# A change to a kernel

A Trainium2 kernel in Tile. Each change is traced through the code before it is run; then its result is given, and at the end why.

## The inputs

From the reference program:

~~~python
D_MODEL = 1024
BATCH = 1
SEQ = 1024
DEPTH = 1
GLA_HEADS = 4
GLA_DK = 64
GLA_DV = 128
GLA_RANK = 16
GLA_TAU = 16.0
GLA_CHUNK = 64
SGU_GROUPS = 4
SGU_DC = 128
SGU_CHUNK = 128
D_FF = 4 * D_MODEL
EPS = 1e-6
GLA_QK = GLA_HEADS * GLA_DK
GLA_V = GLA_HEADS * GLA_DV
SGU_W = SGU_GROUPS * SGU_DC
D_MIX = GLA_V + SGU_W
IN_SIZES = (GLA_QK, GLA_QK, GLA_V, GLA_V, GLA_RANK, GLA_RANK, SGU_W, SGU_W)
D_IN = GLA_QK * 2 + GLA_V * 2 + GLA_RANK * 2 + SGU_W * 2
SPLIT_POINTS = (GLA_QK, 2 * GLA_QK, 2 * GLA_QK + GLA_V, 2 * GLA_QK + 2 * GLA_V,
                2 * GLA_QK + 2 * GLA_V + GLA_RANK, 2 * GLA_QK + 2 * GLA_V + 2 * GLA_RANK,
                2 * GLA_QK + 2 * GLA_V + 2 * GLA_RANK + SGU_W)
_first_inputs = first_inputs
_narrow_inputs = first_inputs
D_MIX_2 = 2 * D_MODEL
D_SSM = D_MIX_2 // 2
SSM_HEAD_DIM = 64
SSM_HEADS = D_SSM // SSM_HEAD_DIM
SSM_GROUPS = 2
SSM_HEADS_PER_GROUP = SSM_HEADS // SSM_GROUPS
D_STATE = 128
D_CONV = 5
CHUNK = 128
def setup_inputs(seed=0):
    out = dict(first_inputs(seed))
    for name, value in second_inputs(seed + 1).items():
        if name != "x":
            out[name + "_2"] = value
    for name, value in third_inputs(seed + 2).items():
        if name != "x":
            out[name + "_3"] = value
    return out
def setup_inputs(seed=0):
    import zlib
    import numpy as np
    out = dict(_drawn_inputs(seed))
    spreads = {}
    factors = {}
    for name, (base, spread) in spreads.items():
        noise = np.random.default_rng([zlib.crc32(name.encode()), seed]).standard_normal(out[name].shape)
        drawn = base * np.exp(spread * noise) if base else spread * noise
        out[name] = __import__('jax').numpy.asarray(drawn.astype(out[name].dtype))
    for name, factor in factors.items():
        out[name] = (out[name] * factor).astype(out[name].dtype)
    return out
~~~

## The kernel

This version passes the check below. Parts that the changes do not touch are left out, as marked.

~~~python
import math
from contextlib import ExitStack
import numpy as np
import concourse.bass as bass
import concourse.tile as tile
from concourse import mybir
from concourse._compat import with_exitstack
from concourse.masks import make_identity
F32 = mybir.dt.float32
F32R = mybir.dt.float32r
BF16 = mybir.dt.bfloat16
U8 = mybir.dt.uint8
I32 = mybir.dt.int32
AF = mybir.ActivationFunctionType
OP = mybir.AluOpType
AX = mybir.AxisListType
PSUM = bass.MemoryType.PSUM
DRAM = bass.MemoryType.DRAM
S = 1024
NT = 8
ROW_BUFS = 34
PCOLS = {}
_n = 0
for _name, _w in (
    ("nm", 8), ("ba", 4), ("glag", 4), ("sgug", 4), ("nmlp", 8),
    ("leg", 8), ("leb", 8), ("cw2", 60), ("cb2", 12), ("subln", 1),
    ("ln3", 8), ("cw3", 248), ("cb3", 8), ("cng", 8), ("cnb", 8), ("bpw", 8), ("lb", 16),
    ("on", 8), ("peg", 8),
):
    PCOLS[_name] = (_n, _w)
    _n += _w
NPCOL = _n
class Kern:
    def __init__(self, ctx, tc, a):
        self.tc, self.nc, self.a = tc, tc.nc, a
        nc = self.nc
        e = ctx.enter_context
        self.cst = e(tc.tile_pool(name="cst", bufs=1))
        self.big = e(tc.tile_pool(name="big", bufs=2))
        self.rows = e(tc.tile_pool(name="rows", bufs=ROW_BUFS))
        self.sm = e(tc.tile_pool(name="sm", bufs=2))
        self.ps = e(tc.tile_pool(name="ps", bufs=2, space=PSUM))
        self.dr = e(tc.tile_pool(name="dr", bufs=1, space=DRAM))
        c = self.cst
        self.pv = c.tile([128, NPCOL], F32, name="pv")
        nc.sync.dma_start(self.pv, a["params"])
        self.ident = c.tile([128, 128], F32, name="ident")
        make_identity(nc, self.ident)
    def row(self, dt=F32, name="r", shape=(128, 1024)):
        return self.rows.tile(list(shape), dt, name=name, tag="row")
    def mm(self, shape=(128, 1024)):
        return self.ps.tile(list(shape), F32, name="mm", tag="mm")
    def tp(self, shape=(128, 4, 128)):
        return self.ps.tile(list(shape), F32, name="tp", tag="tp")
    def ax(self, shape=(128, 4, 128)):
        return self.ps.tile(list(shape), F32, name="ax", tag="ax")
    def small(self, shape, name, dt=F32, bufs=2):
        return self.sm.tile(list(shape), dt, name=name, tag=name, bufs=bufs)
    def p(self, name, i=0, n=1):
        o, w = PCOLS[name]
        return self.pv[:, o + i:o + i + n]
    def dram(self, name, shape, dt=F32):
        return self.dr.tile(list(shape), dt, name=name, tag=name)
    def bcast_row(self, name, n, off=0, dst=None):
        src = self.a[name]
        if dst is None:
            dst = self.row(name="bc_" + name)[:, :n]
        self.nc.sync.dma_start(dst, bass.AP(tensor=src.tensor, offset=src.offset + off, ap=[[0, 128], [1, n]]))
        return dst
    def weights(self, src, shape):
        nc = self.nc
        raw = self.big.tile([128, 2048], F32, name="wraw", tag="wraw")
        nc.sync.dma_start(raw, src)
        hi = self.big.tile([128, 2048], F32R, name="whi", tag="whi")
        lo = self.big.tile([128, 2048], F32R, name="wlo", tag="wlo")
        for s in (slice(0, 1024), slice(1024, 2048)):
            nc.scalar.copy(hi[:, s], raw[:, s])
            nc.vector.tensor_sub(lo[:, s], raw[:, s], hi[:, s].bitcast(F32))
        v = lambda t: t.rearrange("p (k c) -> p k c", k=shape[0])
        return v(hi), v(lo)
    def mm3(self, out, lhs, rhs, first=True, last=True):
        t = self.nc.tensor
        t.matmul(out, lhs[0], rhs[0], start=first, stop=False)
        t.matmul(out, lhs[0], rhs[1], start=False, stop=False)
        t.matmul(out, lhs[1], rhs[0], start=False, stop=last)
    def proj_t(self, w, j, hT, m=128):
        out = self.mm((m, 1024))
        nk = len(hT)
        for h in range(2):
            for k in range(nk):
                s = slice(h * 512, h * 512 + 512)
                c = slice(j * m, j * m + m)
                self.mm3(out[:, s], (w[0][:, k, c], w[1][:, k, c]), (hT[k][0][:, s], hT[k][1][:, s]),
                         k == 0, k == nk - 1)
        return out
    def proj_n(self, w, hT, toks, n):
        out = self.mm((128, len(toks), n))
        nk = len(hT)
        for i, t in enumerate(toks):
            s = slice(t * 128, t * 128 + 128)
            for k in range(nk):
                self.mm3(out[:, i], (hT[k][0][:, s], hT[k][1][:, s]), (w[0][:, k], w[1][:, k]),
                         k == 0, k == nk - 1)
        return out
    def split(self, src, name="h"):
        hi, lo = self.row(F32R, name + "h"), self.row(F32R, name + "l")
        self.nc.scalar.copy(hi, src)
        self.nc.vector.tensor_sub(lo, src, hi.bitcast(F32))
        return hi, lo
    def rsqrt(self, ssq, shape, scale, eps, name="rs"):
        nc = self.nc
        if len(shape) > 2:
            r = self.row(name=name, shape=[128, 3] + shape[1:])
            v, y, t = r[:, 0], r[:, 1], r[:, 2]
        else:
            v, y, t = (self.small(shape, name + x) for x in "vyt")
        nc.vector.tensor_scalar(v, ssq, scale, eps, op0=OP.mult, op1=OP.add)
        nc.vector.tensor_scalar(y.bitcast(I32), v.bitcast(I32), 1, None, op0=OP.logical_shift_right)
        nc.vector.tensor_scalar(y.bitcast(I32), y.bitcast(I32), -1, 0x5F3759DF, op0=OP.mult, op1=OP.add)
        nc.vector.tensor_scalar(v, v, -0.5, None, op0=OP.mult)
        for _ in range(3):
            nc.vector.tensor_mul(t, y, y)
            nc.vector.tensor_mul(t, t, v)
            nc.vector.scalar_tensor_tensor(y, t, 1.5, y, op0=OP.add, op1=OP.mult)
        return y
    def norm_t(self, X, g, eps, b=None, ln=False, keep=None):
        nc = self.nc
        hT = [(self.row(F32R, "hTh"), self.row(F32R, "hTl")) for _ in range(8)]
        for half in range(2):
            xn = []
            rs = None
            if not ln:
                ssq = self.small([128, 4], "ssq")
                for i in range(4):
                    j = self.row(BF16, "junk")
                    nc.scalar.activation(j, X[half * 4 + i], AF.Square, accum_out=ssq[:, i:i + 1])
                rs = self.rsqrt(ssq, [128, 4], 1.0 / 1024, eps)
            else:
                mv = self.small([128, 4, 2], "mv")
                for i in range(4):
                    st = self.small([128, 2, 6], "bst")
                    for s in range(2):
                        nc.vector.bn_stats(st[:, s], X[half * 4 + i][:, s * 512:s * 512 + 512])
                    nc.vector.bn_aggr(mv[:, i], st)
                rs = self.rsqrt(mv[:, :, 1], [128, 4], 1.0, eps)
            for i in range(4):
                x = X[half * 4 + i]
                y = self.row(name="xn")
                if ln:
                    nc.vector.tensor_scalar(y, x, mv[:, i, 0:1], rs[:, i:i + 1], op0=OP.subtract, op1=OP.mult)
                else:
                    nc.vector.tensor_scalar(y, x, rs[:, i:i + 1], None, op0=OP.mult)
                xn.append(y)
                if keep is not None:
                    keep(half * 4 + i, y)
            for k in range(8):
                p = self.tp()
                for i in range(4):
                    nc.tensor.transpose(p[:, i], xn[i][:, k * 128:k * 128 + 128], self.ident)
                s = slice(half * 512, half * 512 + 512)
                hi, lo = hT[k][0][:, s], hT[k][1][:, s]
                pf = p.rearrange("p a b -> p (a b)")
                gc = self.p(g, k)
                if b is None:
                    nc.scalar.activation(hi, pf, AF.Copy, scale=gc)
                    nc.vector.scalar_tensor_tensor(lo, pf, gc, hi.bitcast(F32), op0=OP.mult, op1=OP.subtract)
                else:
                    f = self.row(name="lnf", shape=(128, 512))
                    nc.scalar.activation(f, pf, AF.Identity, bias=self.p(b, k), scale=gc)
                    nc.scalar.copy(hi, f)
                    nc.vector.tensor_sub(lo, f, hi.bitcast(F32))
        return hT
    def load_rows(self, src):
        X = []
        for t in range(8):
            r = self.row(name="X")
            self.nc.sync.dma_start(r, src[t * 128:t * 128 + 128])
            X.append(r)
        return X
    def out_add(self, X, mixT, wname, g0):
        nc = self.nc
        for g in range(len(mixT) // 4):
            for c in range(2):
                w = self.weights(self.a[wname][g0 + g, c], (4, 512))
                for tpair in range(4):
                    t0 = tpair * 2
                    p = self.proj_n(w, mixT[g * 4:g * 4 + 4], (t0, t0 + 1), 512)
                    for i in range(2):
                        x = X[t0 + i][:, c * 512:c * 512 + 512]
                        nc.vector.tensor_add(x, p[:, i], x)
    def gate2(self, p, out):
        t = self.row(name="gt")
        self.nc.scalar.activation(t, p, AF.Tanh, scale=0.5)
        self.nc.vector.scalar_tensor_tensor(out, t, 1.0, p, op0=OP.add, op1=OP.mult)
def block(f):
    def g(K, X):
        with K.tc.tile_pool(name=f.__name__, bufs=1) as K.blk:
            return f(K, X)
    return g
@block
def block1(K, X):
    nc, a = K.nc, K.a
    hT = K.norm_t(X, "nm", 1e-6)
    mixd = K.dram("mixd1", [8, 128, 1024])
    gated = K.dram("gated1", [4, 128, 1024])
    wsT = K.blk.tile([128, 4, 128], F32, name="wsT")
    nc.sync.dma_start(wsT, a["wsT"])
    bsB = K.blk.tile([128, 4, 128], F32, name="bsB")
# ... lines 209 to 220 left out
        ssq = K.small([128, 8], "ssq8")
        nc.vector.tensor_reduce(ssq, sq, axis=AX.X, op=OP.add)
        rs = K.rsqrt(ssq, [128, 8], 1.0 / 128, 1e-6, "rs8")
# ... lines 224 to 232 left out
    for g in range(4):
        mx = K.row(name="sgu")
        for h in range(2):
            p = K.ax()
            for i in range(4):
                t = h * 4 + i
                nc.tensor.matmul(p[:, i], sv[t // 2][:, t % 2, g * 128:g * 128 + 128], wsT[:, g], start=True, stop=True)
            o = mx[:, h * 512:h * 512 + 512]
            nc.vector.scalar_tensor_tensor(o.rearrange("p (a b) -> p a b", a=4), p, K.p("sgug", g),
                                           bsB[:, g:g + 1].to_broadcast([128, 4, 128]), op0=OP.mult, op1=OP.add)
        nc.gpsimd.tensor_mul(mx, mx, su[g])
        nc.sync.dma_start(mixd[4 + g], mx)
    for g in range(2):
        w = K.weights(a["w_in1"][4 + g], (8, 256))
        for j in range(2):
            p = K.proj_t(w, j, hT)
            r = K.row(name="g1")
            K.gate2(p, r)
            nc.sync.dma_start(gated[2 * g + j], r)
    waf = K.row(name="waf", shape=(128, 8, 32))
    nc.sync.dma_start(waf, a["w_a1"])
    wah, wal = (K.row(F32R, n, (128, 8, 32)) for n in ("wah", "wal"))
    nc.scalar.copy(wah, waf)
    nc.vector.tensor_sub(wal, waf, wah.bitcast(F32))
    p = K.proj_t((wah, wal), 0, hT, 32)
    aT = K.row(name="aT")
    nc.scalar.copy(aT[:32], p)
    w2 = K.blk.tile([32, 4, 128], F32, name="w2a")
    nc.gpsimd.memset(w2, 0.0)
    nc.sync.dma_start(w2[0:16, :, 0:64], a["w_a2f"])
    nc.sync.dma_start(w2[16:32, :, 64:128], a["w_a2b"])
    scm = K.blk.tile([128, 1024], BF16, name="scm")
    nc.gpsimd.memset(scm, 1.0)
    scm3 = scm.rearrange("p (n c) -> p n c", c=64)
    nc.gpsimd.memset(scm3[0:64, :, 0:1], 0.0)
    nc.gpsimd.memset(scm3[64:128, :, 63:64], 0.0)
    C = []
    E1, M1 = [], []
    for h in range(4):
        p = K.mm()
        for s in range(2):
            nc.tensor.matmul(p[:, s * 512:s * 512 + 512], w2[:, h], aT[:32, s * 512:s * 512 + 512], start=True, stop=True)
        e, m = K.row(name="le"), K.row(name="lm")
        nc.scalar.activation(e, p, AF.Abs, bias=K.p("ba", h))
        nc.vector.tensor_scalar(m, p, K.p("ba", h), 0.0, op0=OP.add, op1=OP.min)
        nc.scalar.activation(e, e, AF.Exp, scale=-1.0)
        E1.append(e)
        M1.append(m)
    for h in range(4):
        e, m = E1[h], M1[h]
        nc.scalar.activation(e, e, AF.Ln, bias=1.0)
        nc.vector.tensor_sub(m, m, e)
        c = K.row(name="cum")
        nc.vector.tensor_tensor_scan(c[0:64], scm[0:64], m[0:64], 0.0, op0=OP.mult, op1=OP.add)
        nc.vector.tensor_tensor_scan(c[64:128, ::-1], scm[64:128, ::-1], m[64:128, ::-1], 0.0, op0=OP.mult, op1=OP.add)
        C.append(c)
    KD = [K.row(name="kd") for _ in range(4)]
    QD = [K.row(name="qd") for _ in range(4)]
    for dst, gi, sc in ((KD, 6, 1.0), (QD, 7, 0.125)):
        w = K.weights(a["w_in1"][gi], (8, 256))
        for j in range(2):
            p = K.proj_t(w, j, hT)
            for hh in range(2):
                src = p[64 * hh:64 * hh + 64]
                nc.scalar.activation(dst[2 * j + hh][0:64], src, AF.Copy, scale=sc)
                nc.vector.tensor_scalar(dst[2 * j + hh][64:128], src, sc, None, op0=OP.mult)
    V = [K.row(name="v", shape=(128, 2, 512)) for _ in range(4)]
    for g in range(2):
        w = K.weights(a["w_in1"][8 + g], (8, 256))
        for q in range(2):
            p = K.proj_n(w, hT, range(q * 4, q * 4 + 4), 256)
            for i in range(2):
                nc.scalar.copy(V[q * 2 + i][:, :, g * 256:g * 256 + 256], p[:, 2 * i:2 * i + 2])
    vt = lambda t, h: V[t // 2][:, t % 2, h * 128:h * 128 + 128]
    jp = K.row(name="jp", shape=(128, 128))
    nc.gpsimd.iota(jp, pattern=[[1, 128]], base=0, channel_multiplier=-1, allow_small_or_imprecise_dtypes=True)
    mk = K.blk.tile([128, 2, 128], U8, name="mk1")
    nc.vector.tensor_scalar(mk[:, 0], jp, 0.0, None, op0=OP.is_ge)
    nc.vector.tensor_scalar(mk[:, 1], jp, 0.0, None, op0=OP.is_lt)
    nc.vector.memset(mk[0:64, 0, 64:128], 0)
    nc.vector.memset(mk[64:128, 1, 0:64], 0)
    hg = K.small([128, 4], "hglag", bufs=1)
    nc.vector.tensor_scalar(hg, K.p("glag", 0, 4), 0.5, None, op0=OP.mult)
    for h in range(4):
        c = C[h]
        c3 = c.rearrange("p (n c) -> p n c", c=64)
        cm, cl, dec = (K.small([128, 16], n) for n in ("cm", "cl", "dec"))
        nc.vector.tensor_copy(cm[0:64], c3[0:64, :, 32])
        nc.vector.tensor_copy(cm[64:128], c3[64:128, :, 31])
        nc.vector.tensor_copy(cl[0:64], c3[0:64, :, 63])
        nc.vector.tensor_copy(cl[64:128], c3[64:128, :, 0])
        nc.scalar.activation(dec, cl, AF.Exp, scale=1.0 / 16)
        v3 = lambda t: t.rearrange("p (n c) -> p n c", c=64)
        d, dl = K.row(name="d"), K.row(name="dl")
        nc.vector.tensor_tensor(v3(d), c3, cm[:, :, None].to_broadcast([128, 16, 64]), op=OP.subtract)
        nc.gpsimd.tensor_tensor(v3(dl), c3, cl[:, :, None].to_broadcast([128, 16, 64]), op=OP.subtract)
        qi, ki, qb, kl = (K.row(name=n) for n in ("qi", "ki", "qb", "kl"))
        nc.scalar.activation(qi, d, AF.Exp, scale=1.0 / 16)
        nc.vector.tensor_mul(qi, qi, QD[h])
        nc.scalar.activation(ki, d, AF.Exp, scale=-1.0 / 16)
        nc.vector.tensor_mul(ki, ki, KD[h])
        nc.scalar.activation(qb, c, AF.Exp, scale=1.0 / 16)
        nc.gpsimd.tensor_mul(qb, qb, QD[h])
        nc.scalar.activation(kl, dl, AF.Exp, scale=-1.0 / 16)
        nc.vector.tensor_mul(kl, kl, KD[h])
        AT = K.row(name="AT", shape=(128, 8, 128))
        nc.gpsimd.memset(AT, 0.0)
        for half in range(2):
            for dr in range(2):
                p = K.ax()
                for i in range(4):
                    s = slice((half * 4 + i) * 128, (half * 4 + i) * 128 + 128)
                    pr = slice(64 * dr, 64 * dr + 64)
                    nc.tensor.matmul(p[:, i], ki[pr, s], qi[pr, s], start=True, stop=True)
                nc.vector.copy_predicated(AT[:, half * 4:half * 4 + 4], mk[:, dr:dr + 1].to_broadcast([128, 4, 128]), p)
        kn = K.row(name="kn", shape=(128, 8, 128))
        for half in range(2):
            p = K.tp()
            for i in range(4):
                t = half * 4 + i
                nc.tensor.transpose(p[:, i], kl[:, t * 128:t * 128 + 128], K.ident)
            nc.scalar.copy(kn[:, half * 4:half * 4 + 4], p)
        kv = [K.row(name="kv", shape=(128, 8, 128)) for _ in range(2)]
        for q in range(2):
            for u in range(2):
                p = K.ax()
                pr = slice(64 * u, 64 * u + 64)
                for i in range(4):
                    t = q * 4 + i
                    nc.tensor.matmul(p[:, i], kn[pr, t], vt(t, h)[pr], start=True, stop=True)
                nc.scalar.copy(kv[q][:, u::2], p)
        Si = [K.row(name="Si", shape=(128, 8, 128)) for _ in range(2)]
        at = lambda L, n: L[n // 8][:, n % 8]
        nc.gpsimd.memset(at(Si, 0)[0:64], 0.0)
        nc.gpsimd.memset(at(Si, 15)[64:128], 0.0)
        for n in range(15):
            f, b = slice(0, 64), slice(64, 128)
            m = 15 - n
            nc.vector.scalar_tensor_tensor(at(Si, n + 1)[f], at(Si, n)[f], dec[f, n:n + 1], at(kv, n)[f], op0=OP.mult, op1=OP.add)
            nc.vector.scalar_tensor_tensor(at(Si, m - 1)[b], at(Si, m)[b], dec[b, m:m + 1], at(kv, m)[b], op0=OP.mult, op1=OP.add)
        on = K.row(name="on", shape=(128, 8, 128))
        for half in range(2):
            p = K.ax()
            for i in range(4):
                t = half * 4 + i
                nc.tensor.matmul(p[:, i], AT[:, t], vt(t, h), start=True, stop=False, skip_group_check=True)
                for u in range(2):
                    n = 2 * t + u
                    nc.tensor.matmul(p[64 * u:64 * u + 64, i], qb[:, n * 64:n * 64 + 64], at(Si, n), start=False, stop=True, skip_group_check=True)
            nc.scalar.copy(on[:, half * 4:half * 4 + 4], p)
        sq = K.row(name="osq", shape=(128, 8, 128))
        nc.gpsimd.tensor_mul(sq, on, on)
        ssq = K.small([128, 8], "ssq8")
        nc.vector.tensor_reduce(ssq, sq, axis=AX.X, op=OP.add)
        rs = K.rsqrt(ssq, [128, 8], 1.0 / 128, 1e-6, "rs8")
        nc.vector.tensor_tensor(on, on, rs[:, :, None].to_broadcast([128, 8, 128]), op=OP.mult)
        gt = K.row(name="gl")
        nc.sync.dma_start(gt, gated[h])
        mx = K.row(name="mxg")
        for half in range(2):
            p = K.tp()
            for i in range(4):
                nc.tensor.transpose(p[:, i], on[:, half * 4 + i], K.ident)
            s = slice(half * 512, half * 512 + 512)
            nc.vector.scalar_tensor_tensor(mx[:, s], p.rearrange("p a b -> p (a b)"), hg[:, h:h + 1], gt[:, s], op0=OP.mult, op1=OP.mult)
        nc.sync.dma_start(mixd[h], mx)
    X = K.load_rows(a["x"])
    for part in (1, 0):
        mixT = []
        for k in range(4):
            r = K.row(name="mixr")
            nc.sync.dma_start(r, mixd[part * 4 + k])
            mixT.append(K.split(r, "mx"))
        K.out_add(X, mixT, "w_out1", part)
    K.dbg("x_mix", X)
    hT = K.norm_t(X, "nmlp", 1e-6)
    for g in range(8):
        h1 = []
        for u in range(2):
            w = K.weights(a["w_mlp1"][2 * g + u], (8, 256))
            for j in range(2):
                p = K.proj_t(w, j, hT)
                r, s = K.row(name="mr"), K.row(name="ms")
                hi, lo = K.row(F32R, "m1h"), K.row(F32R, "m1l")
                nc.scalar.activation(r, p, AF.Relu)
                nc.vector.scalar_tensor_tensor(s, p, 0.0, r, op0=OP.max, op1=OP.mult)
                nc.scalar.activation(hi, r, AF.Square)
                nc.vector.tensor_sub(lo, s, hi.bitcast(F32))
                h1.append((hi, lo))
        K.out_add(X, h1, "w_mlp2", g)
    K.dbg("x_mlp", X)
    gB = K.bcast_row("final_norm_g", 1024)
    for half in range(2):
        ssq = K.small([128, 4], "ssq")
        for i in range(4):
            j = K.row(BF16, "junk")
            nc.scalar.activation(j, X[half * 4 + i], AF.Square, accum_out=ssq[:, i:i + 1])
        rs = K.rsqrt(ssq, [128, 4], 1.0 / 1024, 1e-6)
        for i in range(4):
            x = X[half * 4 + i]
            nc.vector.scalar_tensor_tensor(x, x, rs[:, i:i + 1], gB, op0=OP.mult, op1=OP.mult)
    return X
ALPHA = 2.0 ** 0.25
LAM_INIT = 0.8 - 0.6 * math.exp(0.0)
def ln_rows(K, X, g, b, eps):
    nc = K.nc
    for half in range(2):
        mv = K.small([128, 4, 2], "mv")
        for i in range(4):
            st = K.small([128, 2, 6], "bst")
            for s in range(2):
                nc.vector.bn_stats(st[:, s], X[half * 4 + i][:, s * 512:s * 512 + 512])
            nc.vector.bn_aggr(mv[:, i], st)
        rs = K.rsqrt(mv[:, :, 1], [128, 4], 1.0, eps)
        for i in range(4):
            x = X[half * 4 + i]
            nc.vector.tensor_scalar(x, x, mv[:, i, 0:1], rs[:, i:i + 1], op0=OP.subtract, op1=OP.mult)
            nc.gpsimd.tensor_mul(x, x, g)
            nc.vector.tensor_add(x, x, b)
def quad_rsqrt(K, sq, ones, scale, eps):
    p = K.ax((128, 2, 128))
    for hf in range(2):
        for j in range(4):
            t = hf * 4 + j
            K.nc.tensor.matmul(p[32 * j:32 * j + 32, hf], ones[:, 0:32], sq[:, t * 128:t * 128 + 128], start=True, stop=True)
    return K.rsqrt(p, [128, 2, 128], scale, eps, "rsq")
def spread(K, rs, x, out):
    for hf in range(2):
        p = K.tp()
        for j in range(4):
            K.nc.tensor.matmul(p[:, j], K.ident[:, 32 * j:32 * j + 1].to_broadcast([128, 128]), rs[:, hf], start=True, stop=True)
        s = slice(hf * 512, hf * 512 + 512)
        K.nc.vector.tensor_tensor(out[:, s], p.rearrange("p a b -> p (a b)"), x[:, s], op=OP.mult)
@block
def block2(K, X):
# ... lines 468 to 471 left out
    nc.gpsimd.tensor_scalar(bA, bA, ALPHA, None, op0=OP.mult)
    def keep(t, y):
        nc.gpsimd.tensor_mul(X[t], y, gA)
        nc.gpsimd.tensor_add(X[t], X[t], bA)
        nc.sync.dma_start(hd[t], X[t])
    hT = K.norm_t(X, "leg", 1e-5, b="leb", ln=True, keep=keep)
    xd = K.dram("xd", [8, 128, 1024])
    cwh = K.blk.tile([128, 72], F32, name="cwh")
# ... lines 480 to 482 left out
    BN = [K.row(name="BN", shape=(128, 4, 2, 128)) for _ in range(2)]
# ... lines 484 to 519 left out
    sb = lambda n: K.blk.tile([128, 8, 32], F32, name=n)
# ... lines 521 to 531 left out
    pb = K.blk.tile([128, 32 + 32 + 16], F32, name="pb")
# ... lines 533 to 539 left out
    nc.scalar.activation(u, u, AF.Exp, scale=-1.0)
# ... lines 541 to 556 left out
    tri = K.blk.tile([128, 2, 128], F32, name="tri")
    nc.vector.tensor_scalar(tri[:, 0], jp, 0.0, None, op0=OP.is_ge)
    nc.vector.tensor_scalar(tri[:, 1], jp, 0.0, None, op0=OP.is_le)
    ones = K.blk.tile([128, 128], F32, name="ones")
# ... lines 561 to 602 left out
    vd = K.dram("vd", [8, 128, 8, 128])
    qd, kd, gd = (K.dram(n, [8, 128, 1024]) for n in ("qd", "kd", "gd"))
    mixd = K.dram("mixd2", [16, 128, 1024])
    def z_group(g):
        w = K.weights(a["w_z"][g], (8, 256))
        for q in range(2):
            p = K.proj_n(w, hT, range(q * 4, q * 4 + 4), 256)
            r = K.row(name="z", shape=(128, 4, 256))
            K.gate2(p.rearrange("p a b -> p (a b)"), r.rearrange("p a b -> p (a b)"))
            nc.sync.dma_start(zd[q * 4:q * 4 + 4].rearrange("t p c -> p t c")[:, :, g * 256:g * 256 + 256], r)
    def qkvg_group(g):
        for name, dst in (("w_q", qd), ("w_k", kd), ("w_g", gd)):
# ... lines 615 to 633 left out
    ssg = K.blk.tile([128, 1024], F32, name="ssg")
    K.bcast_row("ssm_norm_g", 1024, dst=ssg)
    nc.gpsimd.tensor_scalar(ssg, ssg, 0.5, None, op0=OP.mult)
    def ssd_chunk(c):
# ... lines 638 to 648 left out
        for d in range(2):
            for g in range(2):
                R = K.row(name="R", shape=(128, 8, 128))
# ... lines 652 to 681 left out
        ssq = K.small([128, 2], "ssq2")
# ... lines 683 to 685 left out
        rs = K.rsqrt(ssq, [128, 2], 0.25 / 512, 1e-5, "rs2")
# ... lines 687 to 704 left out
    lam = K.blk.tile([128, 2], F32, name="lam")
# ... lines 706 to 708 left out
    nlam = K.blk.tile([128, 1], F32, name="nlam")
    nc.vector.scalar_tensor_tensor(nlam, lam[:, 1:2], -LAM_INIT, lam[:, 0:1], op0=OP.add, op1=OP.subtract)
    sg = K.blk.tile([128, 1], F32, name="sgl")
    nc.vector.tensor_scalar(sg, K.p("subln"), 0.5 * (1.0 - LAM_INIT), None, op0=OP.mult)
    dist = K.blk.tile([128, 1920], mybir.dt.float16, name="dist")
# ... lines 714 to 718 left out
    for h in range(8):
        slope = 2.0 ** -(h + 1)
        Q, KH, KL = [], [], []
# ... lines 722 to 739 left out
        gt = K.row(name="ga")
        nc.sync.dma_start(gt, gd[h])
        oT = K.row(name="oT")
        for qp in range(4):
            wh = K.big.tile([128, 8, 256], F32R, name="wTh", tag="whi")
            wl = K.big.tile([128, 8, 256], F32R, name="wTl", tag="wlo")
            for u in range(2):
                qt = 2 * qp + u
                E = []
# ... lines 749 to 782 left out
        rs = quad_rsqrt(K, sq, ones, 1.0 / 128, 1e-5)
        mx = K.row(name="mxa")
        spread(K, rs, oT, mx)
        nc.vector.scalar_tensor_tensor(mx, mx, sg, gt, op0=OP.mult, op1=OP.mult)
        nc.sync.dma_start(mixd[8 + h], mx)
    X = []
    for t in range(8):
        r = K.row(name="X")
        nc.sync.dma_start(r, hd[t])
        X.append(r)
    for part in range(4):
        mixT = []
        for k in range(4):
            r = K.row(name="mixr")
            nc.sync.dma_start(r, mixd[part * 4 + k])
            mixT.append(K.split(r, "mx"))
        K.out_add(X, mixT, "w_out2", part)
    gB, bB = K.bcast_row("ln_g2", 1024), K.bcast_row("ln_b2", 1024)
    ln_rows(K, X, gB, bB, 1e-5)
    return X
@block
def block3(K, X):
    nc, a = K.nc, K.a
    xd = K.dram("xd3", [8, 128, 1024])
    for t in range(8):
        nc.sync.dma_start(xd[t], X[t])
    hT = K.norm_t(X, "ln3", 1e-6)
    yd, cgd, hgd = (K.dram(n, [8, 128, 1024]) for n in ("yd3", "cgd3", "hgd3"))
    mixd = K.dram("mixd3", [8, 128, 1024])
    lbt = K.blk.tile([128, 4, 8], F32, name="lbt")
# ... lines 813 to 821 left out
    ong = K.blk.tile([128, 8], F32, name="ong")
    nc.vector.tensor_scalar(ong, K.p("on", 0, 8), 0.25, None, op0=OP.mult)
    ctr = K.blk.tile([128, 128], F32, name="ctr")
    nc.vector.tensor_scalar(ctr, K.ident, 1.0 / 128, None, op0=OP.subtract)
    ones = K.blk.tile([128, 32], F32, name="ones3")
    nc.gpsimd.memset(ones, 1.0)
    lvm = K.blk.tile([128, 6, 512], U8, name="lvm")
# ... lines 829 to 837 left out
    def conv_block(j):
# ... lines 839 to 846 left out
        nc.scalar.activation(y, v, AF.Identity, scale=wc(30), bias=K.p("cb3", j))
# ... lines 848 to 856 left out
        rs = quad_rsqrt(K, sq, ones, 1.0 / 128, 1e-6)
        spread(K, rs, y, y)
        nc.scalar.activation(y, y, AF.Identity, scale=K.p("cng", j), bias=K.p("cnb", j))
        nc.scalar.activation(sq, y, AF.Tanh, scale=0.5)
        nc.vector.scalar_tensor_tensor(y, sq, 1.0, y, op0=OP.add, op1=OP.mult)
        nc.sync.dma_start(yd[j], y)
    def gate_group(name, g, dst):
        w = K.weights(a[name][g], (8, 256))
        for j in range(2):
            p = K.proj_t(w, j, hT)
            r = K.row(name="g3")
            K.gate2(p, r)
            nc.sync.dma_start(dst[2 * g + j], r)
    def hgrn_v(g):
        w = K.weights(a["w_hi"][g], (8, 256))
        V = [K.row(name="v3", shape=(128, 4, 2, 128)) for _ in range(2)]
        for q in range(2):
            p = K.proj_n(w, hT, range(q * 4, q * 4 + 4), 256)
            nc.scalar.copy(V[q].rearrange("p a b c -> p (a b c)"), p.rearrange("p a b -> p (a b)"))
        return V
    def hgrn(h, V):
        vt = lambda t: V[t // 4][:, t % 4, h % 2]
# ... lines 879 to 885 left out
        nc.scalar.activation(k, p, AF.Sigmoid, scale=-1.0)
        nc.vector.tensor_scalar(F, F, oml[:, h:h + 1], lb[:, h:h + 1], op0=OP.mult, op1=OP.add)
        nc.vector.tensor_scalar(k, k, oml[:, h:h + 1], None, op0=OP.mult)
        AT = K.row(name="AT3", shape=(128, 8, 128))
        for half in range(2):
# ... lines 891 to 917 left out
        kn = K.row(name="kn3", shape=(128, 8, 128))
        for half in range(2):
# ... lines 920 to 925 left out
        for qq in range(2):
# ... lines 927 to 936 left out
        on = K.row(name="on3", shape=(128, 8, 128))
        for half in range(2):
# ... lines 939 to 949 left out
        ssq = K.small([128, 8], "ssq8")
        nc.vector.tensor_reduce(ssq, sq, axis=AX.X, op=OP.add)
        rs = K.rsqrt(ssq, [128, 8], 0.25 / 128, 1e-6, "rs8")
        nc.vector.tensor_tensor(on, on, rs[:, :, None].to_broadcast([128, 8, 128]), op=OP.mult)
        gt = K.row(name="gl3")
        nc.sync.dma_start(gt, hgd[h])
        mx = K.row(name="mx3")
        for half in range(2):
# ... lines 958 to 963 left out
    for g in range(4):
        conv_block(2 * g)
        conv_block(2 * g + 1)
        V = hgrn_v(g)
# ... lines 968 to 976 left out
    X = []
    mixT = []
# ... lines 979 to 982 left out
    for g in range(4):
        w = K.weights(a["w_pw2"][g], (8, 256))
        for j in range(2):
            b = 2 * g + j
            p = K.proj_t(w, j, yT)
            r, gt = K.row(name="pw"), K.row(name="pwg")
            nc.sync.dma_start(gt, cgd[b])
            nc.scalar.activation(r, p, AF.Identity, scale=0.5, bias=K.p("bpw", b))
            nc.vector.scalar_tensor_tensor(r, r, 0.5, gt, op0=OP.mult, op1=OP.mult)
            nc.sync.dma_start(yd[b], r)
    for part in range(4):
        mixT = []
        for k in range(4):
            r = K.row(name="mixr")
            nc.sync.dma_start(r, (yd if part < 2 else mixd)[(part % 2) * 4 + k])
            mixT.append(K.split(r, "mx"))
        K.out_add(X, mixT, "w_out3", part)
    hT = K.norm_t(X, "peg", 1e-6)
    wp = []
    pT = []
    for k in range(2):
        r = K.row(name="wpp")
        nc.sync.dma_start(r, a["w_pp"][k])
        wp.append(K.split(r, "wp"))
        r = K.row(name="pT")
        nc.sync.dma_start(r, a["pT"][k])
# ... lines 1009 to 1027 left out
    for half in range(2):
        ssq = K.small([128, 4], "ssq")
# ... lines 1030 to 1032 left out
        rs = K.rsqrt(ssq, [128, 4], 1.0 / 1024, 1e-6)
        for i in range(4):
            t = half * 4 + i
            nc.vector.scalar_tensor_tensor(X[t], X[t], rs[:, i:i + 1], gB, op0=OP.mult, op1=OP.mult)
            nc.sync.dma_start(a["out"][t * 128:t * 128 + 128], X[t])
def _cols(w, order, n=256):
    w = w.reshape(8, 128, w.shape[-1])
    return np.ascontiguousarray(np.stack([w[:, :, c:c + n].transpose(1, 0, 2).reshape(128, 8 * n) for c in order]))
def _rows4(w):
    g = w.shape[0] // 512
    w = w.reshape(g, 4, 128, 2, 512)
    return np.ascontiguousarray(w.transpose(0, 3, 2, 1, 4).reshape(g, 2, 128, 2048))
def _kcol(v):
    return v.reshape(-1, 128).T
# ... lines 1047 to 1110 left out
def tile_three_blocks(ctx, tc, a):
    K = Kern(ctx, tc, a)
    K.dbg = lambda name, X: None
    X = K.load_rows(a["x"])
    X = block1(K, X)
    X = block2(K, X)
    block3(K, X)
def kernel(**inputs):
# ... lines 1119 to 1122 left out
    for name, v in layout(inputs).items():
        v = np.ascontiguousarray(v)
        arrays[f"in_{name}_dram"] = v
        a[name] = nc.dram_tensor(f"in_{name}_dram", v.shape, mybir.dt.from_np(v.dtype), kind="ExternalInput").ap()
    a["out"] = nc.dram_tensor("out_0_dram", (S, 1024), F32, kind="ExternalOutput").ap()
# ... lines 1128 to 1132 left out
~~~

## The check

Each version is built for the chip and then run in the instruction-level simulator with its race detector on. The run must end, and the outputs must be finite and agree with the reference within bounds. A version can fail by a data race, a semaphore race, a deadlock, NaN or inf, wrong values, a read of memory that it has not written, or a refusal by the build. The simulator fills memory that was never written with NaN and refuses most reads of bytes that still belong to an earlier tile. Tile gives a tile its slot at its first write; tiles of one tag take their slots in the order in which the code first writes them, while other ready work may be reordered; a deadlock over slots is found when the kernel is built. The race detector takes semaphore waits and drains, with what follows from them, as order. Queue order serves between TensorE's matmuls and transposes, except in the row-tile case below; on another engine it does not order a compute instruction's write after an earlier compute instruction's read, whatever the distance. It also counts as data races, when nothing orders them, two engines on one PSUM bank and 32-partition quadrant, reads included; two matmuls from different row tiles of one tiling mode into one bank and quadrant; and two Pool instructions in which different Q7 cores both read or both write the same 16 partitions, the cores being counted from each operand's start partition. A wait on an engine's compute instruction covers its earlier compute instructions. Most reads of SBUF or PSUM bytes last written under another tensor's name are refused, padding included.

## Change 1, to the kernel above

~~~diff
--- before.py
+++ after.py
@@ -33,6 +33,7 @@
 class Kern:
     def __init__(self, ctx, tc, a):
         self.tc, self.nc, self.a = tc, tc.nc, a
+        self.pool_low = False
         nc = self.nc
         e = ctx.enter_context
         self.cst = e(tc.tile_pool(name="cst", bufs=1))
@@ -69,13 +70,14 @@
         return dst
     def weights(self, src, shape):
         nc = self.nc
+        low = nc.gpsimd if self.pool_low else nc.vector
         raw = self.big.tile([128, 2048], F32, name="wraw", tag="wraw")
         nc.sync.dma_start(raw, src)
         hi = self.big.tile([128, 2048], F32R, name="whi", tag="whi")
         lo = self.big.tile([128, 2048], F32R, name="wlo", tag="wlo")
         for s in (slice(0, 1024), slice(1024, 2048)):
             nc.scalar.copy(hi[:, s], raw[:, s])
-            nc.vector.tensor_sub(lo[:, s], raw[:, s], hi[:, s].bitcast(F32))
+            low.tensor_sub(lo[:, s], raw[:, s], hi[:, s].bitcast(F32))
         v = lambda t: t.rearrange("p (k c) -> p k c", k=shape[0])
         return v(hi), v(lo)
     def mm3(self, out, lhs, rhs, first=True, last=True):
@@ -114,14 +116,14 @@
             v, y, t = r[:, 0], r[:, 1], r[:, 2]
         else:
             v, y, t = (self.small(shape, name + x) for x in "vyt")
+        k, d = 0.703952253, 1.0 + 3.1e-7
         nc.vector.tensor_scalar(v, ssq, scale, eps, op0=OP.mult, op1=OP.add)
         nc.vector.tensor_scalar(y.bitcast(I32), v.bitcast(I32), 1, None, op0=OP.logical_shift_right)
-        nc.vector.tensor_scalar(y.bitcast(I32), y.bitcast(I32), -1, 0x5F3759DF, op0=OP.mult, op1=OP.add)
-        nc.vector.tensor_scalar(v, v, -0.5, None, op0=OP.mult)
-        for _ in range(3):
+        nc.vector.tensor_scalar(y.bitcast(I32), y.bitcast(I32), -1, 0x5F1FFFF9, op0=OP.mult, op1=OP.add)
+        for c, e in ((-1.0, 2.38924456), (-0.5 * k ** 3 * d, 1.5 * k * d)):
             nc.vector.tensor_mul(t, y, y)
-            nc.vector.tensor_mul(t, t, v)
-            nc.vector.scalar_tensor_tensor(y, t, 1.5, y, op0=OP.add, op1=OP.mult)
+            nc.vector.scalar_tensor_tensor(t, t, c, v, op0=OP.mult, op1=OP.mult)
+            nc.vector.scalar_tensor_tensor(y, t, e, y, op0=OP.add, op1=OP.mult)
         return y
     def norm_t(self, X, g, eps, b=None, ln=False, keep=None):
         nc = self.nc
@@ -132,8 +134,9 @@
             if not ln:
                 ssq = self.small([128, 4], "ssq")
                 for i in range(4):
-                    j = self.row(BF16, "junk")
-                    nc.scalar.activation(j, X[half * 4 + i], AF.Square, accum_out=ssq[:, i:i + 1])
+                    y = self.row(name="xn")
+                    nc.scalar.activation(y, X[half * 4 + i], AF.Square, accum_out=ssq[:, i:i + 1])
+                    xn.append(y)
                 rs = self.rsqrt(ssq, [128, 4], 1.0 / 1024, eps)
             else:
                 mv = self.small([128, 4, 2], "mv")
@@ -145,14 +148,14 @@
                 rs = self.rsqrt(mv[:, :, 1], [128, 4], 1.0, eps)
             for i in range(4):
                 x = X[half * 4 + i]
-                y = self.row(name="xn")
                 if ln:
+                    y = self.row(name="xn")
+                    xn.append(y)
                     nc.vector.tensor_scalar(y, x, mv[:, i, 0:1], rs[:, i:i + 1], op0=OP.subtract, op1=OP.mult)
                 else:
-                    nc.vector.tensor_scalar(y, x, rs[:, i:i + 1], None, op0=OP.mult)
-                xn.append(y)
+                    nc.vector.tensor_scalar(xn[i], x, rs[:, i:i + 1], None, op0=OP.mult)
                 if keep is not None:
-                    keep(half * 4 + i, y)
+                    keep(half * 4 + i, xn[i])
             for k in range(8):
                 p = self.tp()
                 for i in range(4):
@@ -177,17 +180,26 @@
             self.nc.sync.dma_start(r, src[t * 128:t * 128 + 128])
             X.append(r)
         return X
-    def out_add(self, X, mixT, wname, g0):
-        nc = self.nc
-        for g in range(len(mixT) // 4):
-            for c in range(2):
-                w = self.weights(self.a[wname][g0 + g, c], (4, 512))
-                for tpair in range(4):
-                    t0 = tpair * 2
-                    p = self.proj_n(w, mixT[g * 4:g * 4 + 4], (t0, t0 + 1), 512)
-                    for i in range(2):
-                        x = X[t0 + i][:, c * 512:c * 512 + 512]
-                        nc.vector.tensor_add(x, p[:, i], x)
+    def out_add(self, X, mixT, wname, g0, last=False):
+        order = [(c, t) for c in range(2) for t in range(4)]
+        if last:
+            order.sort(key=lambda x: x[1])
+        w = {}
+        for c, tpair in order:
+            if c not in w:
+                w[c] = self.weights(self.a[wname][g0, c], (4, 512))
+            t0 = tpair * 2
+            p = self.proj_n(w[c], mixT, (t0, t0 + 1), 512)
+            for i in range(2):
+                x = X[t0 + i][:, c * 512:c * 512 + 512]
+                self.nc.vector.tensor_add(x, p[:, i], x)
+    def mix_rows(self, d, k0):
+        out = []
+        for k in range(4):
+            r = self.row(name="mixr")
+            self.nc.sync.dma_start(r, d[k0 + k])
+            out.append(self.split(r, "mx"))
+        return out
     def gate2(self, p, out):
         t = self.row(name="gt")
         self.nc.scalar.activation(t, p, AF.Tanh, scale=0.5)
@@ -242,21 +254,14 @@
                                            bsB[:, g:g + 1].to_broadcast([128, 4, 128]), op0=OP.mult, op1=OP.add)
         nc.gpsimd.tensor_mul(mx, mx, su[g])
         nc.sync.dma_start(mixd[4 + g], mx)
-    for g in range(2):
-        w = K.weights(a["w_in1"][4 + g], (8, 256))
-        for j in range(2):
-            p = K.proj_t(w, j, hT)
-            r = K.row(name="g1")
-            K.gate2(p, r)
-            nc.sync.dma_start(gated[2 * g + j], r)
     waf = K.row(name="waf", shape=(128, 8, 32))
     nc.sync.dma_start(waf, a["w_a1"])
     wah, wal = (K.row(F32R, n, (128, 8, 32)) for n in ("wah", "wal"))
     nc.scalar.copy(wah, waf)
     nc.vector.tensor_sub(wal, waf, wah.bitcast(F32))
     p = K.proj_t((wah, wal), 0, hT, 32)
-    aT = K.row(name="aT")
-    nc.scalar.copy(aT[:32], p)
+    aT = K.blk.tile([32, 1024], F32, name="aT")
+    nc.scalar.copy(aT, p)
     w2 = K.blk.tile([32, 4, 128], F32, name="w2a")
     nc.gpsimd.memset(w2, 0.0)
     nc.sync.dma_start(w2[0:16, :, 0:64], a["w_a2f"])
@@ -266,44 +271,6 @@
     scm3 = scm.rearrange("p (n c) -> p n c", c=64)
     nc.gpsimd.memset(scm3[0:64, :, 0:1], 0.0)
     nc.gpsimd.memset(scm3[64:128, :, 63:64], 0.0)
-    C = []
-    E1, M1 = [], []
-    for h in range(4):
-        p = K.mm()
-        for s in range(2):
-            nc.tensor.matmul(p[:, s * 512:s * 512 + 512], w2[:, h], aT[:32, s * 512:s * 512 + 512], start=True, stop=True)
-        e, m = K.row(name="le"), K.row(name="lm")
-        nc.scalar.activation(e, p, AF.Abs, bias=K.p("ba", h))
-        nc.vector.tensor_scalar(m, p, K.p("ba", h), 0.0, op0=OP.add, op1=OP.min)
-        nc.scalar.activation(e, e, AF.Exp, scale=-1.0)
-        E1.append(e)
-        M1.append(m)
-    for h in range(4):
-        e, m = E1[h], M1[h]
-        nc.scalar.activation(e, e, AF.Ln, bias=1.0)
-        nc.vector.tensor_sub(m, m, e)
-        c = K.row(name="cum")
-        nc.vector.tensor_tensor_scan(c[0:64], scm[0:64], m[0:64], 0.0, op0=OP.mult, op1=OP.add)
-        nc.vector.tensor_tensor_scan(c[64:128, ::-1], scm[64:128, ::-1], m[64:128, ::-1], 0.0, op0=OP.mult, op1=OP.add)
-        C.append(c)
-    KD = [K.row(name="kd") for _ in range(4)]
-    QD = [K.row(name="qd") for _ in range(4)]
-    for dst, gi, sc in ((KD, 6, 1.0), (QD, 7, 0.125)):
-        w = K.weights(a["w_in1"][gi], (8, 256))
-        for j in range(2):
-            p = K.proj_t(w, j, hT)
-            for hh in range(2):
-                src = p[64 * hh:64 * hh + 64]
-                nc.scalar.activation(dst[2 * j + hh][0:64], src, AF.Copy, scale=sc)
-                nc.vector.tensor_scalar(dst[2 * j + hh][64:128], src, sc, None, op0=OP.mult)
-    V = [K.row(name="v", shape=(128, 2, 512)) for _ in range(4)]
-    for g in range(2):
-        w = K.weights(a["w_in1"][8 + g], (8, 256))
-        for q in range(2):
-            p = K.proj_n(w, hT, range(q * 4, q * 4 + 4), 256)
-            for i in range(2):
-                nc.scalar.copy(V[q * 2 + i][:, :, g * 256:g * 256 + 256], p[:, 2 * i:2 * i + 2])
-    vt = lambda t, h: V[t // 2][:, t % 2, h * 128:h * 128 + 128]
     jp = K.row(name="jp", shape=(128, 128))
     nc.gpsimd.iota(jp, pattern=[[1, 128]], base=0, channel_multiplier=-1, allow_small_or_imprecise_dtypes=True)
     mk = K.blk.tile([128, 2, 128], U8, name="mk1")
@@ -313,38 +280,64 @@
     nc.vector.memset(mk[64:128, 1, 0:64], 0)
     hg = K.small([128, 4], "hglag", bufs=1)
     nc.vector.tensor_scalar(hg, K.p("glag", 0, 4), 0.5, None, op0=OP.mult)
-    for h in range(4):
-        c = C[h]
-        c3 = c.rearrange("p (n c) -> p n c", c=64)
+    kd, qd = K.dram("kd1", [4, 64, 1024]), K.dram("qd1", [4, 64, 1024])
+    vd = K.dram("vd1", [4, 128, 8, 128])
+    for dst, gi, sc in ((kd, 6, 1.0), (qd, 7, 0.125)):
+        w = K.weights(a["w_in1"][gi], (8, 256))
+        for j in range(2):
+            p = K.proj_t(w, j, hT)
+            r = K.row(name="kq")
+            nc.scalar.activation(r, p, AF.Copy, scale=sc)
+            nc.sync.dma_start(dst[2 * j:2 * j + 2].rearrange("h d t -> (h d) t"), r)
+    for g in range(2):
+        w = K.weights(a["w_in1"][8 + g], (8, 256))
+        for q in range(2):
+            p = K.proj_n(w, hT, range(q * 4, q * 4 + 4), 256)
+            r = K.row(name="v", shape=(128, 4, 2, 128))
+            nc.scalar.copy(r.rearrange("p a b c -> p (a b c)"), p.rearrange("p a b -> p (a b)"))
+            for j in range(2):
+                nc.sync.dma_start(vd[2 * g + j][:, q * 4:q * 4 + 4], r[:, :, j])
+    v3 = lambda t: t.rearrange("p (n c) -> p n c", c=64)
+    def decays(h):
+        e, m = K.row(name="le"), K.row(name="lm")
+        for s in range(2):
+            sl = slice(s * 512, s * 512 + 512)
+            p = K.ax((128, 512))
+            nc.tensor.matmul(p, w2[:, h], aT[:, sl], start=True, stop=True)
+            nc.scalar.activation(e[:, sl], p, AF.Abs, bias=K.p("ba", h))
+            nc.vector.tensor_scalar(m[:, sl], p, K.p("ba", h), 0.0, op0=OP.add, op1=OP.min)
+        nc.scalar.activation(e, e, AF.Exp, scale=-1.0)
+        nc.scalar.activation(e, e, AF.Ln, bias=1.0)
+        nc.vector.tensor_sub(m, m, e)
+        c = K.row(name="cum")
+        nc.vector.tensor_tensor_scan(c[0:64], scm[0:64], m[0:64], 0.0, op0=OP.mult, op1=OP.add)
+        nc.vector.tensor_tensor_scan(c[64:128, ::-1], scm[64:128, ::-1], m[64:128, ::-1], 0.0, op0=OP.mult, op1=OP.add)
+        return c
+    def gla(h, c):
+        kk, qq, V = K.row(name="kk"), K.row(name="qq"), K.row(name="V", shape=(128, 8, 128))
+        for u in range(2):
+            nc.sync.dma_start(kk[64 * u:64 * u + 64], kd[h])
+            nc.sync.dma_start(qq[64 * u:64 * u + 64], qd[h])
+        nc.sync.dma_start(V, vd[h])
+        c3 = v3(c)
         cm, cl, dec = (K.small([128, 16], n) for n in ("cm", "cl", "dec"))
         nc.vector.tensor_copy(cm[0:64], c3[0:64, :, 32])
         nc.vector.tensor_copy(cm[64:128], c3[64:128, :, 31])
         nc.vector.tensor_copy(cl[0:64], c3[0:64, :, 63])
         nc.vector.tensor_copy(cl[64:128], c3[64:128, :, 0])
         nc.scalar.activation(dec, cl, AF.Exp, scale=1.0 / 16)
-        v3 = lambda t: t.rearrange("p (n c) -> p n c", c=64)
-        d, dl = K.row(name="d"), K.row(name="dl")
-        nc.vector.tensor_tensor(v3(d), c3, cm[:, :, None].to_broadcast([128, 16, 64]), op=OP.subtract)
-        nc.gpsimd.tensor_tensor(v3(dl), c3, cl[:, :, None].to_broadcast([128, 16, 64]), op=OP.subtract)
-        qi, ki, qb, kl = (K.row(name=n) for n in ("qi", "ki", "qb", "kl"))
-        nc.scalar.activation(qi, d, AF.Exp, scale=1.0 / 16)
-        nc.vector.tensor_mul(qi, qi, QD[h])
-        nc.scalar.activation(ki, d, AF.Exp, scale=-1.0 / 16)
-        nc.vector.tensor_mul(ki, ki, KD[h])
-        nc.scalar.activation(qb, c, AF.Exp, scale=1.0 / 16)
-        nc.gpsimd.tensor_mul(qb, qb, QD[h])
-        nc.scalar.activation(kl, dl, AF.Exp, scale=-1.0 / 16)
-        nc.vector.tensor_mul(kl, kl, KD[h])
-        AT = K.row(name="AT", shape=(128, 8, 128))
-        nc.gpsimd.memset(AT, 0.0)
-        for half in range(2):
-            for dr in range(2):
-                p = K.ax()
-                for i in range(4):
-                    s = slice((half * 4 + i) * 128, (half * 4 + i) * 128 + 128)
-                    pr = slice(64 * dr, 64 * dr + 64)
-                    nc.tensor.matmul(p[:, i], ki[pr, s], qi[pr, s], start=True, stop=True)
-                nc.vector.copy_predicated(AT[:, half * 4:half * 4 + 4], mk[:, dr:dr + 1].to_broadcast([128, 4, 128]), p)
+        qi, ki, kl = (K.row(name=n) for n in ("qi", "ki", "kl"))
+        nc.vector.tensor_tensor(v3(kl), c3, cl[:, :, None].to_broadcast([128, 16, 64]), op=OP.subtract)
+        nc.scalar.activation(kl, kl, AF.Exp, scale=-1.0 / 16)
+        nc.vector.tensor_mul(kl, kl, kk)
+        nc.vector.tensor_tensor(v3(qi), c3, cm[:, :, None].to_broadcast([128, 16, 64]), op=OP.subtract)
+        nc.scalar.activation(ki, qi, AF.Exp, scale=-1.0 / 16)
+        nc.vector.tensor_mul(ki, ki, kk)
+        nc.scalar.activation(qi, qi, AF.Exp, scale=1.0 / 16)
+        nc.vector.tensor_mul(qi, qi, qq)
+        nc.scalar.activation(c, c, AF.Exp, scale=1.0 / 16)
+        nc.gpsimd.tensor_mul(c, c, qq)
+        qb = c
         kn = K.row(name="kn", shape=(128, 8, 128))
         for half in range(2):
             p = K.tp()
@@ -359,8 +352,18 @@
                 pr = slice(64 * u, 64 * u + 64)
                 for i in range(4):
                     t = q * 4 + i
-                    nc.tensor.matmul(p[:, i], kn[pr, t], vt(t, h)[pr], start=True, stop=True)
+                    nc.tensor.matmul(p[:, i], kn[pr, t], V[pr, t], start=True, stop=True)
                 nc.scalar.copy(kv[q][:, u::2], p)
+        AT = K.row(name="AT", shape=(128, 8, 128))
+        nc.gpsimd.memset(AT, 0.0)
+        for half in range(2):
+            for dr in range(2):
+                p = K.ax()
+                for i in range(4):
+                    s = slice((half * 4 + i) * 128, (half * 4 + i) * 128 + 128)
+                    pr = slice(64 * dr, 64 * dr + 64)
+                    nc.tensor.matmul(p[:, i], ki[pr, s], qi[pr, s], start=True, stop=True)
+                nc.vector.copy_predicated(AT[:, half * 4:half * 4 + 4], mk[:, dr:dr + 1].to_broadcast([128, 4, 128]), p)
         Si = [K.row(name="Si", shape=(128, 8, 128)) for _ in range(2)]
         at = lambda L, n: L[n // 8][:, n % 8]
         nc.gpsimd.memset(at(Si, 0)[0:64], 0.0)
@@ -375,7 +378,7 @@
             p = K.ax()
             for i in range(4):
                 t = half * 4 + i
-                nc.tensor.matmul(p[:, i], AT[:, t], vt(t, h), start=True, stop=False, skip_group_check=True)
+                nc.tensor.matmul(p[:, i], AT[:, t], V[:, t], start=True, stop=False, skip_group_check=True)
                 for u in range(2):
                     n = 2 * t + u
                     nc.tensor.matmul(p[64 * u:64 * u + 64, i], qb[:, n * 64:n * 64 + 64], at(Si, n), start=False, stop=True, skip_group_check=True)
@@ -388,22 +391,32 @@
         nc.vector.tensor_tensor(on, on, rs[:, :, None].to_broadcast([128, 8, 128]), op=OP.mult)
         gt = K.row(name="gl")
         nc.sync.dma_start(gt, gated[h])
-        mx = K.row(name="mxg")
         for half in range(2):
             p = K.tp()
             for i in range(4):
                 nc.tensor.transpose(p[:, i], on[:, half * 4 + i], K.ident)
             s = slice(half * 512, half * 512 + 512)
-            nc.vector.scalar_tensor_tensor(mx[:, s], p.rearrange("p a b -> p (a b)"), hg[:, h:h + 1], gt[:, s], op0=OP.mult, op1=OP.mult)
-        nc.sync.dma_start(mixd[h], mx)
+            nc.vector.scalar_tensor_tensor(gt[:, s], p.rearrange("p a b -> p (a b)"), hg[:, h:h + 1], gt[:, s], op0=OP.mult, op1=OP.mult)
+        return gt
+    def gates(g):
+        w = K.weights(a["w_in1"][4 + g], (8, 256))
+        for j in range(2):
+            p = K.proj_t(w, j, hT)
+            r = K.row(name="g1")
+            K.gate2(p, r)
+            nc.sync.dma_start(gated[2 * g + j], r)
+    C = [decays(0), decays(1)]
+    mix = [gla(0, C[0])]
+    gates(0)
+    C.append(decays(2))
+    mix.append(gla(1, C[1]))
+    gates(1)
+    C.append(decays(3))
+    mix.append(gla(2, C[2]))
     X = K.load_rows(a["x"])
-    for part in (1, 0):
-        mixT = []
-        for k in range(4):
-            r = K.row(name="mixr")
-            nc.sync.dma_start(r, mixd[part * 4 + k])
-            mixT.append(K.split(r, "mx"))
-        K.out_add(X, mixT, "w_out1", part)
+    K.out_add(X, K.mix_rows(mixd, 4), "w_out1", 1)
+    mix.append(gla(3, C[3]))
+    K.out_add(X, [K.split(m, "mx") for m in mix], "w_out1", 0, last=True)
     K.dbg("x_mix", X)
     hT = K.norm_t(X, "nmlp", 1e-6)
     for g in range(8):
@@ -419,13 +432,13 @@
                 nc.scalar.activation(hi, r, AF.Square)
                 nc.vector.tensor_sub(lo, s, hi.bitcast(F32))
                 h1.append((hi, lo))
-        K.out_add(X, h1, "w_mlp2", g)
+        K.out_add(X, h1, "w_mlp2", g, last=g == 7)
     K.dbg("x_mlp", X)
     gB = K.bcast_row("final_norm_g", 1024)
     for half in range(2):
         ssq = K.small([128, 4], "ssq")
         for i in range(4):
-            j = K.row(BF16, "junk")
+            j = K.row(name="junk")
             nc.scalar.activation(j, X[half * 4 + i], AF.Square, accum_out=ssq[:, i:i + 1])
         rs = K.rsqrt(ssq, [128, 4], 1.0 / 1024, 1e-6)
         for i in range(4):
@@ -791,12 +804,7 @@
         nc.sync.dma_start(r, hd[t])
         X.append(r)
     for part in range(4):
-        mixT = []
-        for k in range(4):
-            r = K.row(name="mixr")
-            nc.sync.dma_start(r, mixd[part * 4 + k])
-            mixT.append(K.split(r, "mx"))
-        K.out_add(X, mixT, "w_out2", part)
+        K.out_add(X, K.mix_rows(mixd, part * 4), "w_out2", part, last=part == 3)
     gB, bB = K.bcast_row("ln_g2", 1024), K.bcast_row("ln_b2", 1024)
     ln_rows(K, X, gB, bB, 1e-5)
     return X
@@ -991,12 +999,7 @@
             nc.vector.scalar_tensor_tensor(r, r, 0.5, gt, op0=OP.mult, op1=OP.mult)
             nc.sync.dma_start(yd[b], r)
     for part in range(4):
-        mixT = []
-        for k in range(4):
-            r = K.row(name="mixr")
-            nc.sync.dma_start(r, (yd if part < 2 else mixd)[(part % 2) * 4 + k])
-            mixT.append(K.split(r, "mx"))
-        K.out_add(X, mixT, "w_out3", part)
+        K.out_add(X, K.mix_rows(yd if part < 2 else mixd, (part % 2) * 4), "w_out3", part, last=part == 3)
     hT = K.norm_t(X, "peg", 1e-6)
     wp = []
     pT = []
~~~

### Trace

1. The diff, hunk by hunk.
   - `pool_low = False` is added, and `weights` picks `low` from it.
   - `rsqrt` gets new constants, two rounds instead of three, and `v` is no longer scaled by -0.5.
   - `norm_t` drops the BF16 `junk` rows. `Square` now writes into the `xn` rows (tag `row`).
   - `out_add` is rewritten with a `w` dict and a `last` ordering (tags `wraw`, `whi`, `wlo`). `mix_rows` is added.
   - In block1 the early gate loop over `w_in1[4 + g]` is removed, and `aT` moves from a row to `K.blk` as `[32, 1024]`.
   - The `C`, `KD`, `QD`, `V` rows are removed. DRAM tiles `kd1`, `qd1`, `vd1` are added, with functions `decays` (tag `ax`), `gla` and `gates`, and a new sequence of calls.
   - The first `out_add` of block1 now sits before `gla(3, ...)`.
   - The final `junk` becomes F32. Blocks 2 and 3 use `mix_rows` and `last=part == 3`.

2. `weights`: `self.pool_low` is never set true in the printed lines, so `low` is `nc.vector` and the instruction is the old one. If some unseen line did set it, GpSimd would read and write SBUF only, which is legal for it.

3. `rsqrt`: does the algebra hold? Let y0 be the seed. Round one has c = -1 and e = 2.38924456, so t = -y0²·v and y' = y0(2.38924456 - v·y0²). Round two has c = -0.5k³d and e = 1.5kd. It gives y = y'(1.5kd - 0.5k³d·v·y'²) = d·(k·y')·(1.5 - 0.5·v·(k·y')²). That is one Newton step on k·y', with k = 0.703952253 supplied late. At v = 1 the seed is 0x5F1FFFF9 - 0x1FC00000 = 0x3F5FFFF9, about 0.875. Then y' = 0.875·(2.38924 - 0.765625) = 1.42067 and k·y' = 1.00008. The second step leaves about 1e-8, plus d - 1 = 3.1e-7. The seed is computed in fp32 as the old one was, so its rounding is of the order of 100 units in the last place, far below the seed error. `scalar_tensor_tensor(t, t, c, v)` is (t·c)·v, as wanted. For `quad_rsqrt` only `ssq` is in PSUM, and it is the single tensor input of the first instruction. The values stand.

4. `norm_t`: without `ln`, `xn[0..3]` are first written by the ScalarE `Square`, then overwritten by `tensor_scalar(xn[i], x, ...)`. That is a write after write across engines on one tile, which Tile tracks and waits on. With `ln`, `y` is appended before it is written and `keep` receives `xn[i]`. Rows: 8 of X, 4 of `xn`, 16 of hT make 28. The second half's four `xn` bring at most 32 of the 34, even with none of the first four released.

5. `out_add`: each printed caller passes four pairs (`h1` is 2·2, `mix` is 4, `mix_rows` is 4), so dropping the `// 4` loop loses nothing. With `last=True` the order is (0,0),(1,0),(0,1),(1,1), ... ,(1,3). Both `w[0]` and `w[1]` stay live, taking both slots of `whi` and of `wlo`. No third weight tile is first written inside the call, so no cycle over slots forms. Each X half-row gets the same single add as before.

6. `aT`: `proj_t(..., 32)` gives `[32, 1024]`, and `nc.scalar.copy(aT, p)` fills the tile wholly. `w2[:, h]` and `aT[:, sl]` both span partitions 0 to 31. The growth is 4 KiB in block1's own pool. `rows` holds 34·4 = 136 KiB and `big` 48 KiB. With the constants near 2.3 KB and the printed `blk` tiles near 12.5 KB, the visible part leaves several KiB below 208 KiB. Lines 209 to 220 and 224 to 232 are left out, so the full total cannot be formed.

7. `decays`: `p = K.ax((128, 512))` is one 2 KiB bank, written by one `start=True` matmul and read by ScalarE and VectorE. Tile serializes two engines on one bank of a tensor. The two halves fill `e` and `m` before the full-row `Exp` and scans. The scan lines and masks are unchanged.

8. `kd`, `qd`: `p` from `proj_t` has heads 2j and 2j+1 on partitions 0-63 and 64-127. The destination view `(h d) t` over `[2, 64, 1024]` puts them in `kd[2j]` and `kd[2j+1]`. `gla` loads `kd[h]` into both halves of `kk`, which matches the old duplication. `vd[2 * g + j][:, q * 4:q * 4 + 4]` and `r[:, :, j]` are both `[128, 4, 128]`. Over g, j and q all four heads and eight token tiles are written before the first `gla`. These reads have their writers.

9. In `gla`, `kl`, `qi` and `ki` are built from `c` before `nc.scalar.activation(c, c, ...)` overwrites it, and `qb = c` follows. `ki` reads `qi` as the difference before `qi` is exponentiated. `V[pr, t]` and `kn[pr, t]` share partitions. The arithmetic is the old arithmetic.

10. `gated`: the array is `[4, 128, 1024]`, and its printed writer is `nc.sync.dma_start(gated[2 * g + j], r)` inside `gates(g)`. The earlier copy of that loop has been deleted. Its reader is `nc.sync.dma_start(gt, gated[h])` inside `gla(h)`. Is each row written before it is read? The calls in code order:
    - `decays(0)`, `decays(1)`, then `gla(0, C[0])` reads `gated[0]`.
    - `gates(0)` writes `gated[0]` and `gated[1]`.
    - `gla(1, C[1])` reads `gated[1]`, written.
    - `gates(1)` writes `gated[2]` and `gated[3]`.
    - `gla(2, ...)` and `gla(3, ...)` read rows 2 and 3, written.
    Only head 0 is out of order: its read is traced before any write of `gated[0]`.

11. Could the scheduler place `gates(0)` ahead of that read? Tile takes dependencies from the traced order, so the later DMA into `gated[0]` is a write after a read and must wait for it. Reordering cannot rescue the value. `gated` is a DRAM tile first written in `gates(0)`, so at the read it has no written bytes at all. The omitted lines of block1 stand between the setup and the SGU part, and nothing printed there names `gated`. The loop that used to fill it is shown deleted. The bytes read are therefore never-written memory. If they were let through as NaN, `gt[:, s]` would be multiplied into `mix[0]` and from there into X.

12. Remaining slots: at `gla(1)`, hT 16, C[1], C[2] and mix[0] make 19, and inside at most about ten rows are live, within 34. At `gla(3)`, hT is finished, and X 8, mix 3 and C[3] leave ample room. The `gt` update in place reads and writes the same elements of `gt`. No cycle over rows appears.

13. Blocks 2 and 3: `mix_rows(mixd, part * 4)` and `(part % 2) * 4` give the old indices. conv_block, hgrn, kernel, layout, qkvg_group and ssd_chunk are partly left out, and the finding does not depend on them.

14. Weighing: steps 2 to 9, 12 and 13 leave no fault. Step 10 gives one that holds on every schedule, early in block1: head 0's gate is loaded before anything has written it. NaN further on would be only its consequence, and a refusal at build over the unplaced tile is a less likely form of the same fault. The forecast is a read of memory never written.

Verdict before the run: it reads memory that it has not written, or goes out of bounds (chance of passing: 3 in 100).

### Result

The version produced NaN or inf.

~~~text
NonfiniteError: gated1_277 has 131072 nan elements, 100%
~~~

## Trying a fix

Steps 10 and 11 found this fault. `gated1_277` is the DRAM tile `gated1`, and 131072 is 128·1024, exactly the row `gated[0]` that `gla(0, C[0])` loads. `gates(0)` must be traced first; the other rows already precede their readers.

~~~diff
--- before.py
+++ after.py
@@ -407,6 +407,6 @@
             nc.sync.dma_start(gated[2 * g + j], r)
     C = [decays(0), decays(1)]
+    gates(0)
     mix = [gla(0, C[0])]
-    gates(0)
     C.append(decays(2))
     mix.append(gla(1, C[1]))
~~~

`gates(0)` now writes `gated[0]` and `gated[1]` before `gla(0, C[0])` loads row 0, so Tile makes that load wait for its writer. No tile is added. At the moved call, hT holds 16 rows and C two; `gt` and `g1` add a few, well under 34. The remaining risk is a second fault hidden behind the NaN, in the two-round `rsqrt` or in left-out lines; nothing printed points to one. Chance of passing: 91 in 100.

The patched version passed the check.

The pass confirms that tracing `gates(0)` before `gla(0, C[0])` cures the fault, and that the two-round `rsqrt` and the left-out lines hid no second failure under this check; the patched version was not run on a chip. The load now waits for the writes it needs. Given up is head 0's work being traced ahead of its gates. Placing `gates(0)` before `C = [decays(0), decays(1)]` would also give write before read.

## Why change 1 failed

By the check's rule, DRAM that was never written holds NaN, and Tile derives dependencies from traced order: a write traced after a read waits for that read and cannot supply its value. Before the change, the loop over all four rows of `gated` stood ahead of the heads and protected these loads. A chip would be harmed too (not run): the code gives head 0 whatever DRAM held as its gate.

The trace in hindsight. The forecast was right about the cause. Step 10 decided it by listing the calls: "Only head 0 is out of order" holds on recount, and the patched version, which moves only `gates(0)`, passed.

The kind of failure forecast in step 14 and the verdict, a read of memory never written, is not the kind reported: the run ended under NaN or inf. Step 14 called NaN "only its consequence", while the message puts it in the unwritten tile itself.

Step 11 leaned on left-out lines of block1 for the absence of another writer, and the 100% count settles that for the row read. Step 4's "at most 32 of the 34" does not hold for the form with `ln`, where `lnf` also takes rows of tag `row`; no failure followed from it. Step 6 left the full SBUF total open, step 12 only estimated the live rows, and step 3 argued the new `rsqrt` by algebra. The passing run of the patched version bears all three out within the check's bounds.

To carry over. When a change moves the writes of a tile, in DRAM or on the chip, relative to its reads, list each part's write and read in call order, starting with the first consumer: Tile preserves a read traced before its write.
